# A change to a kernel

A Trainium2 kernel in raw Bass. Each change is traced through the code before it is run; then its result is given, and at the end why.

## The inputs

From the reference program:

~~~python
D_MODEL = 1024
BATCH = 1
SEQ = 128
DEPTH = 2
DEC_BATCH = 1
DEC_SEQ = 128
PAST_LEN = 128
F32 = jnp.float32
GRID_W = 64
HEAD_DIM = 64
HEADS_PER_GROUP = D_MODEL // (4 * HEAD_DIM)
MIX_WIDTH = 4 * HEADS_PER_GROUP * HEAD_DIM
WIN_HEADS = HEADS_PER_GROUP
WIN_KV_HEADS = WIN_HEADS // 2
WINDOW = 128
BLOCK = 128
DIFF_HEADS = HEADS_PER_GROUP
DIFF_HALF = HEAD_DIM // 2
MLA_HEADS = HEADS_PER_GROUP
MLA_Q_RANK = 3 * D_MODEL // 16
MLA_KV_RANK = D_MODEL // 8
MLA_NOPE = HEAD_DIM
MLA_ROPE = HEAD_DIM // 2
MLA_VDIM = HEAD_DIM
NA_HEADS = HEADS_PER_GROUP
NA_ROWS = 8
NA_COLS = 16
D_FF = ((8 * D_MODEL // 3 + 127) // 128) * 128
N_EXPERTS = 8
TOP_K = 2
D_FF_EXPERT = 7 * D_MODEL // 2
ROPE_THETA = 10000.0
EPS = 1e-6
NEG_INF = -1e30
DENSE_KEY_LIMIT = 2048
Q_BLOCK = 128
IN_WIDTH = sum(IN_SIZES)
kernel_name = 'hybrid_diffusion_parallel_heads_step'
~~~

The reference program's inputs, by name, type and shape:

~~~text
x_prompt: float32 [1, 128, 1024]
x_sample: float32 [1, 128, 1024]
cache_win_k: float32 [1, 2, 2, 128, 64]
cache_win_v: float32 [1, 2, 2, 128, 64]
cache_diff_k: float32 [1, 2, 4, 128, 64]
cache_diff_v: float32 [1, 2, 4, 128, 64]
cache_mla_ckv: float32 [1, 2, 128, 128]
cache_mla_kpe: float32 [1, 2, 128, 32]
cache_na_k: float32 [1, 2, 4, 128, 64]
cache_na_v: float32 [1, 2, 4, 128, 64]
c: float32 [1, 1024]
c_ctx: float32 [1024]
w_ada: float32 [2, 1024, 6144]
b_ada: float32 [2, 6144]
norm_mix_pre: float32 [2, 1024]
norm_mix_post: float32 [2, 1024]
norm_ffn_pre: float32 [2, 1024]
norm_ffn_post: float32 [2, 1024]
w_in: float32 [2, 1024, 2400]
w_o: float32 [2, 1024, 1024]
win_sink: float32 [2, 4]
diff_lq1: float32 [2, 32]
diff_lk1: float32 [2, 32]
diff_lq2: float32 [2, 32]
diff_lk2: float32 [2, 32]
diff_subln: float32 [2, 64]
mla_q_norm: float32 [2, 192]
mla_kv_norm: float32 [2, 128]
mla_wuq: float32 [2, 192, 384]
mla_wukv: float32 [2, 128, 512]
na_rpb: float32 [2, 4, 15, 31]
ffn_w_gate: float32 [1, 1024, 2816]
ffn_w_up: float32 [1, 1024, 2816]
ffn_w_down: float32 [1, 2816, 1024]
moe_router: float32 [1, 1024, 8]
moe_w_gate: float32 [1, 8, 1024, 3584]
moe_w_up: float32 [1, 8, 1024, 3584]
moe_w_down: float32 [1, 8, 3584, 1024]
~~~

## The kernel

This version passes the check below. Parts that the changes do not touch are left out, as marked.

~~~python
import math
from contextlib import ExitStack
import numpy as np
import concourse.bass as bass
from concourse import mybir
F32 = mybir.dt.float32
F32R = mybir.dt.float32r
I32 = mybir.dt.int32
ALU = mybir.AluOpType
ACT = mybir.ActivationFunctionType
AX = mybir.AxisListType.X
P = 128
D = 1024
KT = D // P
# ... lines 15 to 25 left out
UNIT = 2048
NRAW = 6
NSPL = 3
# ... lines 29 to 39 left out
KEYS = {"A": 0, "B0": 1, "B1": 2, "D": 3, "C": 5, "rope": 7}
QZ = {"A": 0, "B0": 1, "B1": 2, "D": 3, "C": 4, "rope": 5}
O_COL = {"A": 0, "B0": 256, "B1": 384, "C": 512, "D": 768}
# ... lines 43 to 45 left out
ITEMS = ["A", "B0", "B1", "D", "C"]
FIRST = [["A", "B0", "B1", "D", "K", "C1"], ["A", "B0", "B1", "D", "Dc", "K", "BM", "C1"]]
# ... lines 48 to 53 left out
PREP_BANK = [{"A": 0, "B0": 2, "B1": 4, "D": 0, "K": 6, "C1": 0},
             {"A": 1, "B0": 3, "B1": 5, "D": 1, "Dc": 3, "K": 1, "BM": 3, "C1": 6}]
SCALE = {"A": HD ** -0.5, "B0": 32 ** -0.5, "B1": 32 ** -0.5, "D": HD ** -0.5, "C": 96 ** -0.5}
# ... lines 57 to 92 left out
        else:
            units += win[:2] + ada(1, 2, 3, 8, 9, 10, 11) + win[2:]
        if l:
            units += ada(1, 12, 13, 14, 15) + wo[:2] + ada(1, 16) + wo[2:3] + ada(1, 17, 18, 19) + wo[3:] + ada(1, 20, 21, 22, 23)
        else:
            units += wo[:1] + ada(0, 12, 13, 14, 15, 16, 17, 18) + wo[1:2] + ada(0, 19, 20, 21) + wo[2:]
            units += ffn[:2] + ada(0, 22, 23) + ada(1, 4, 5, 6, 7) + ffn[2:29]
            units += ada(1, 0, 1) + ffn[29:]
    return units
STREAM = stream()
ADA = [u for u in STREAM if u[0] == "ada"]
SPLIT = [u for u in STREAM if u[0] != "ada"]
AT = {u: r for r, u in enumerate(STREAM)}
FFN_U = SPLIT.index(("ffn", 0, 0))
MOE_R, MOE_U = len(STREAM), len(SPLIT)
SECTIONS = [(l, k) for l in range(DEPTH) for k in (1, 0, 2, 3, 4, 5)]
ROW_BANK = {(0, 1): 0, (0, 0): 0, (1, 1): 2, (1, 0): 1}
COL_BANK = {(1, 0): 6, (0, 1): 1, (0, 0): 1, (0, 4): 6, (1, 4): 6, (1, 5): 7}
ITEM_ADA = [{0: 12, 1: 13, 2: 14, 3: 15, 4: 16, 5: 17, 8: 18, 9: 19}, {8: 16, 9: 17}]
OUT_ADA = [(20, 21), (18, 19)]
ITEM_COLS = [{2: (0, 2), 6: (0, 3)}, {0: (1, 2), 2: (1, 3)}]
def section_of(l, n):
    if l == 0 and n < 8:
        return (0, 1 - n // 2 % 2), 1 - n // 4, n in (4, 6), n in (1, 3)
    return (l, n // 4), n // 2 % 2, n % 4 == 0, n % 4 == 3
def section_end(l, k):
    return ada_end(0, 3 - 2 * k) if l == 0 and k < 2 else ada_end(l, 4 * k + 3)
def row_bank(m):
    return ROW_BANK.get(SECTIONS[m], 7)
def slot(c):
    if c < 9:
        return (c + 2) % 3
    if c == 9:
        return 0
    if c == FFN_U + 1:
        return 3
    if c <= FFN_U:
        return c % 3
    return (c + 2) % 3 if c < win_u(1, NWIN) else -c % 3
def prev_in_slot(c):
    for p in range(c - 1, c - 7, -1):
        if p >= 0 and slot(p) == slot(c):
            return p
    return None
def raw_of(c):
    return AT[SPLIT[c]] if c < MOE_U else c - MOE_U + MOE_R
def ada_end(l, n):
    return ADA.index(("ada", l, n)) + 1
def win_u(l, j):
    return SPLIT.index(("win", l, 0)) + 2 * j
def win_c(l, j, h):
    return SPLIT.index(("win", l, 2 * j + h))
def landed(r):
    def transfers(q):
        return 2 if q < MOE_R and STREAM[q][0] == "ffn" and (STREAM[q][2] < 2 or (STREAM[q][2] + 1) % 3 < 2 and STREAM[q][2] != 3 * NFF - 1) else 1
    return 16 * sum(transfers(q) for q in range(r % NRAW, r + 1, NRAW))
def half_count(q, h):
    return 2 * h + q + 1 if q < 2 else 2 * q + h + 1
def wo_u(l, j):
    return SPLIT.index(("wo", l, 0)) + 2 * j
def y0_count(l, which, j=0):
    return 3 if which else 3 * l + j + 1
def y1_end(l, which, j=0):
    return FFN_U + 3 * NFF if which else wo_u(l, j) + 2
def sq_count(l, which, s, j=0):
    return 6 * l + 4 * which + (s if which else 2 * j + s) + 1
def bcast_row(src, l, n, parts=P):
    return bass.AP(tensor=src.tensor, offset=l * n, ap=[[0, parts], [1, n]])
def program(nc, ins, outs):
    (x_prompt, x_sample, cwk, cwv, cdk, cdv, cckv, ckpe, cnk, cnv, c_lat, c_ctx, w_ada, b_ada,
     n_mix_pre, n_mix_post, n_ffn_pre, n_ffn_post, w_in, w_o, win_sink, lq1, lk1, lq2, lk2, subln,
     q_norm, kv_norm, wuq_d, wukv_d, rpb, fwg, fwu, fwd, router, mwg, mwu, mwd, consts) = ins
    (y_prompt, y_sample, nwk, nwv, ndk, ndv, nckv, nkpe, nnk, nnv) = outs
    with ExitStack() as ctx:
        def sb(name, shape, dt=F32):
            return ctx.enter_context(nc.sbuf_tensor(name, shape, dt))
        def sem(name):
            return ctx.enter_context(nc.semaphore(name))
        mod = sb("mod", [P, DEPTH, 6, KT, 2])
        small = sb("small", [P, 256])
# ... lines 173 to 190 stand in the diff
        mrow = sb("mrow", [P, 2, 512])
        assert nc.sbuf_base % BLOCK_B == 0, nc.sbuf_base
        REGION = 11904
        region_at = nc.sbuf_base
        region = sb("region", [P, REGION])
        def region_r(name, o, shape):
            return nc.alloc_sbuf_tensor_at(name, shape, F32R, offset=region_at + 4 * o)
        y_hi, y_lo = region_r("y_hi", 5120, [P, D]), region_r("y_lo", 9216, [P, D])
        back = region_r("back", 8704, [P, 2, P])
        w_hi4, w_lo4 = region_r("w_hi4", 2048, [P, UNIT]), region_r("w_lo4", 5120, [P, UNIT])
        cst = sb("cst", [P, C_N])
        mtmp = sb("mtmp", [P, KT, 2])
        bcol = sb("bcol", [P, DEPTH, 6, KT])
        gcol = sb("gcol", [P, 4, DEPTH, KT])
        stat = sb("stat", [P, 144])
        par = sb("par", [P, R_N])
        otmp = sb("otmp", [P, 256])
        sm = sb("sm", [P, 2, 32])
        lam = sb("lam", [P, 8])
        pos = sb("pos", [P, 2, 2, NE + 1])
        g_cols = sb("g_cols", [KT, 2, P])
        comb = sb("comb", [P, 2, NE + 1])
        flag = sb("flag", [P, 1], I32)
        from_row, to_row = sb("from_row", [P, NE], I32), sb("to_row", [P, NE], I32)
        h_dram = nc.dram_tensor("h_rows", (2 * P, D), F32, kind="Internal").ap()
        g_dram = [nc.dram_tensor(f"gate_rows{n}", (2, KT, P), F32, kind="Internal").ap() for n in range(2 * DEPTH)]
        y_dram = nc.dram_tensor("y_rows", (3 * P, D), F32, kind="Internal").ap()
        proj = [region[:, s * IN_W:(s + 1) * IN_W] for s in range(2)]
        o1 = 2 * IN_W
        keys = [region[:, o1 + 1024 * s:o1 + 1024 + 2048 * s] for s in range(2)]
        o2 = o1 + 3072
        v_mla = [region[:, o2 + 256 * s:o2 + 256 + 512 * s] for s in range(2)]
        bm = region[:, o2 + 768:o2 + 1280]
        vcache = region[:, o2 + 1280:o2 + 1280 + V_ALL]
        o3 = o2 + 1280 + V_ALL
        kcache = region[:, o3:o3 + K_N]
        wuq = region[:, o3 + K_N:o3 + K_N + 768]
        wukv = region[:, o3 + K_N + 768:o3 + K_N + 1280]
        assert o3 + K_N + 1280 <= REGION, o3 + K_N + 1280
        pt_sb = [proj[1][:, QB:QB + 512], proj[1][:, QD:QD + 512]]
        ct = [xn[:, s, 512:1024] for s in range(2)]
        hT = [region[:, D * s:D * (s + 1)] for s in range(2)]
        hrow = [region[:, 2048 + D * s:2048 + D * (s + 1)] for s in range(2)]
        sil = region[:, 4096:4608]
        hid = region[:, 4608:5120]
        acc = [region[:, 6144 + D * s:6144 + D * (s + 1)] for s in range(2)]
        pick = region[:, 8192:8448].rearrange("p (s c) -> p s c", s=2)
        pickw = region[:, 8448:8704].rearrange("p (s c) -> p s c", s=2)
        gate = region[:, 10240:10241]
        slot_in = region[:, 10248:10280].rearrange("p (s e c) -> p s e c", s=2, c=2)
        gates_e = region[:, 10280:10288]
        pick_all = region[:, 0:2048].rearrange("p (e s c) -> p e s c", e=NE, s=2)
        y_row, g_row = region[:, 5120:6144], region[:, 9216:10240]
        hTn = [region[:, o1 + D * s:o1 + D * (s + 1)] for s in range(2)]
        rt = region[:, 8960:9152].rearrange("p (a b) -> p a b", a=12)
        rtr = region[:, 9152:9216].rearrange("p (k e) -> p k e", k=KT)
        kp4 = [xn[:, 0, 384:512], xn[:, 1, 0:128], xn[:, 1, 128:256]]
        rows_c = region[0:16, 9000:9128]
        rows_s = region[0:16, 9128:9256]
        rows_g = region[0:64, 9256:9384]
        rows_b = region[0:96, 9384:9512]
        junk = region[:, 4096:5120]
        ps = ctx.enter_context(nc.psum_tensor("ps", [P, 8, 512], F32))
        def ident(n=P):
            return cst[0:n, C_ID:C_ID + n]
        def h_of(l, which):
            return hT if which else hTn
        raw_in = [sem(f"raw_in{i}") for i in range(NRAW)]
        hi_done, lo_done, hi_used, used = sem("hi_done"), sem("lo_done"), sem("unit_hi_used"), sem("unit_used")
        in_cst, in_tables, in_c, in_g = sem("in_cst"), sem("in_tables"), sem("in_c"), sem("in_g")
        in_x = [sem("in_x0"), sem("in_x1")]
        in_rtr = sem("in_rtr")
        in_layer = [sem("in_layer0"), sem("in_layer1")]
        cond_T, cond_ready = sem("cond_T"), sem("cond_ready")
        col_T = sem("col_T")
        fill_ready = sem("fill_ready")
        qz_zero, cond_silu, init_T, init_cols = sem("qz_zero"), sem("cond_silu"), sem("init_T"), sem("init_cols")
        ada_used, row_evac, mod_ready = sem("ada_unit_used"), sem("row_evac"), sem("mod_ready")
        win_mm0, y_mm0 = sem("win_s0_done"), sem("y_s0_done")
        nsq, nrs, nxn, nT, nhi, nlo = (sem(n) for n in ("norm_sq", "norm_rstd", "norm_rows", "norm_T", "norm_hi", "norm_lo"))
# ... lines 271 to 294 left out
        out_ctx = [sem("out_ctx0"), sem("out_ctx1")]
        out_x = sem("out_x")
        pool_step, act_step, dve_step = sem("pool_step"), sem("act_step"), sem("dve_step")
        NOUT = 8 * 16
        N_LAYER = (6 + 2 + 6 + 8 + 4) * 16
        def row_ps(m):
            return ps[:, row_bank(m), :]
        def col_ps(l, k):
            return ps[:, COL_BANK.get((l, k), 1), 0:16]
        def np_(s):
            return len(PREP[s])
        def nk_of(s):
            return P * (1 + s)
        def prep_copies(s, step, b):
            nk, k = nk_of(s), keys[s]
            def halves(i, src):
                return [(qz[64 * g:64 * g + 64, i, s, g:4:2, :],
                         ps[64 * g:64 * g + 64, b, src:src + 256].rearrange("p (r q) -> p r q", r=2)) for g in range(2)]
            def quarters(i):
                return [(qz[32 * j:32 * j + 32, i, s, j, :], ps[32 * j:32 * j + 32, b, 0:P]) for j in range(4)]
            def blocks(n, count=1):
                return k[:, KEYS[n] * nk:(KEYS[n] + count) * nk]
            def pairs(n, src, nks):
                return (blocks(n, 2).rearrange("p (r k) -> p r k", r=2)[:, :, nks:nks + src.shape[2]], src)
            if step == "A":
                return halves(QZ["A"], 0) + [(blocks("A"), ps[:, b, 256:256 + nk])]
            if step in ("B0", "B1"):
                return quarters(QZ[step]) + [(blocks(step), ps[:, b, P:P + nk])]
            if step == "D":
                return halves(QZ["D"], 0) + [pairs("D", ps[:, b, 256:512].rearrange("p (r k) -> p r k", r=2), 0)]
            if step == "Dc":
                return [pairs("D", ps[:, b, 0:256].rearrange("p (r k) -> p r k", r=2), P)]
            if step == "C1":
                return [(ct[s][0:96, 0:256], ps[0:96, b, 0:256]), (ct[s][:, 256:256 + nk], ps[:, b, 256:256 + nk])]
            if step == "K":
                return [(blocks("rope"), ps[:, b, 0:nk])]
            if step == "C2":
                return [(small[:, P * s:P * s + P].rearrange("p (a b d) -> p b a d", a=2, b=2),
                         ps[:, b, 256:384].rearrange("p (b a d) -> p b a d", a=2, b=2))] + halves(QZ["C"], 0)
            if step == "C3":
                return [pairs("C", ps[:, b, :].rearrange("p (r k) -> p r k", r=2)[:, :, 0:nk], 0)]
            if step == "C4":
                return [(v_mla[s][:, 0:2 * nk], ps[:, b, 0:2 * nk])]
            return quarters(QZ["rope"])
        def prep_bank(s, step):
            return PREP_BANK[s].get(step, 6)
        def prep_evac_wait(engine, l, s, step):
            t = 0 if (s, step) in FIRST_BY[0] + LATER_BY[0] else 1
            order = FIRST_BY[t] + LATER_BY[t]
            engine.wait_ge(prep_evac[t], len(order) * l + order.index((s, step)) + 1)
        def all_first_wait(engine, l):
            for t in range(2):
                engine.wait_ge(prep_evac[t], len(FIRST_BY[t] + LATER_BY[t]) * l + len(FIRST_BY[t]))
        def all_later_wait(engine, l):
            for t in range(2):
                engine.wait_ge(prep_evac[t], len(FIRST_BY[t] + LATER_BY[t]) * (l + 1))
        def out_view(s):
            return ps[:, 3, 256 * s:256 * s + 256]
        def T_bank(l, which, s):
            return 4 * s if l or which else 4 + 2 * s
        def o_T(s):
            return ps[:, 4 - 4 * s:6 - 4 * s, :]
        def proj_copies(s, j):
            src = ps[:, 2 + 2 * (j % 3) + s, :]
            o = WIN_N * j
            if j:
                return [(proj[s][:, o:o + WIN_N], src[:, 0:WIN_N])]
            return [(proj[s][:, 0:256].rearrange("p (r g d) -> p r g d", r=2, g=2),
                     src[:, 0:256].rearrange("p (g r d) -> p r g d", r=2, g=2)),
                    (proj[s][:, 256:WIN_N], src[:, 256:WIN_N])]
        def score_view(s):
            if s == 0:
                return ps[:, 2, :].rearrange("p (h k) -> p h k", h=4)
            return ps[:, 4:6, :].rearrange("p a (b k) -> p (a b) k", b=2)
        def probs(i):
            return probs_all[:, i // 2 % 2, i % 2, :, :]
        def head_at(it, n):
            return 2 * (n % 2) + n // 2 if it in ("C", "D") else n
        def width(u):
            return 4 * WIN_N if u < MOE_U and SPLIT[u][0] == "win" else UNIT
# ... lines 375 to 385 stand in the diff
            def slot_free(r):
                if r < NRAW:
                    return
                before = STREAM[r - NRAW] if r - NRAW < MOE_R else None
                if before is None:
                    sp.wait_ge(lo_done, r - NRAW - MOE_R + MOE_U + 1)
                elif before[0] == "ada":
                    sp.wait_ge(ada_used, ada_end(*before[1:]))
                else:
                    sp.wait_ge(lo_done, SPLIT.index(before) + 1)
            def fetch(slot, dst, src):
                sp.dma_start(dst, src).then_inc(raw_in[slot], 16)
            def rows4(r, src, rows0, cols, col0):
                slot_free(r)
                fetch(r % NRAW, raw[:, r % NRAW, 0:4 * cols].rearrange("p (k n) -> p k n", k=4),
                      src[rows0:rows0 + 512, col0:col0 + cols].rearrange("(k p) n -> p k n", p=P))
            def ffn_gu(slot, f, h):
                for i, w in enumerate((fwg, fwu)):
                    fetch(slot, raw[:, slot, :].rearrange("p (k n) -> p k n", k=4)[:, :, 256 * i:256 * i + 256],
                          w[0, 512 * h:512 * h + 512, 256 * f:256 * f + 256].rearrange("(k p) n -> p k n", p=P))
            def ffn_d(slot, f):
                fetch(slot, raw[:, slot, :].rearrange("p (t n) -> p t n", t=2),
                      fwd[0, bass.ds(256 * f, 256), :].rearrange("(t p) n -> p t n", p=P))
            def load(r):
                what, l, n = STREAM[r]
                if what == "ada":
                    rows4(r, w_ada[l], 512 * (n % 2), 512, 512 * (n // 2))
                elif what == "win":
                    rows4(r, w_in[l], 512 * (n % 2), WIN_N, WIN_N * (n // 2))
                elif what == "wo":
                    rows4(r, w_o[l], 512 * (n % 2), 512, 512 * (n // 2))
                else:
                    slot_free(r)
                    f, k = (n + 1) // 3, (n + 1) % 3
                    if n < 2:
                        ffn_gu(r % NRAW, 0, n)
                    elif n == 3 * NFF - 1:
                        ffn_d(r % NRAW, NFF - 1)
                    elif k < 2:
                        ffn_gu(r % NRAW, f, k)
                    else:
                        ffn_d(r % NRAW, f - 1)
            for r in range(MOE_R):
                load(r)
            def moe_gu(slot, w, e, j, h):
                fetch(slot, raw[:, slot, :].rearrange("p (k n) -> p k n", k=4),
                      w[0, bass.ds(e, 1), 512 * h:512 * h + 512, bass.ds(512 * j, 512)]
                      .rearrange("a (k p) n -> p (a k) n", p=P))
            def moe_d(slot, e, j, h):
                fetch(slot, raw[:, slot, :].rearrange("p (t n) -> p t n", t=2),
                      mwd[0, bass.ds(e, 1), bass.ds(512 * j + 256 * h, 256), :]
                      .rearrange("a (t p) n -> p (a t) n", p=P))
            def moe_pass(p):
                b = MOE_U + p * 42 * NE
                def free(t, c):
                    sp.wait_ge(lo_done, 6 * t + (c - NRAW + 1))
                def expert(e, first):
                    for k, w in ((0, mwg), (2, mwu)):
                        for h in range(2):
                            if first:
                                slot_free(raw_of(b + k + h))
                            else:
                                free(7 * e, b + k + h)
                            moe_gu(raw_of(b + k + h) % NRAW, w, e, 0, h)
                    def block(j, first):
                        for k, w in ((0, mwg), (2, mwu)):
                            for h in range(2):
                                c = b + 4 + k + h
                                if first:
                                    slot_free(raw_of(c))
                                else:
                                    free(7 * e + (j - 1), c)
                                moe_gu(raw_of(c) % NRAW, w, e, j, h)
                        for h in range(2):
                            c = b + 8 + h
                            if first:
                                slot_free(raw_of(c))
                            else:
                                free(7 * e + (j - 1), c)
                            moe_d(raw_of(c) % NRAW, e, j - 1, h)
# ... lines 466 to 487 left out
        def _(pool):
# ... lines 489 to 505 left out
            def norm_rstd(l, which, s):
                q = 4 * l + 2 * which + s
                pool.wait_ge(nsq, q + 1)
                rstd(stat[:, 3 * q + 2:3 * q + 3], stat[:, 3 * q:3 * q + 1], D * EPS, nrs)
            def post_half(l, s):
                o = 24 + 3 * (4 * l + s)
                pool.wait_ge(psq, sq_count(l, 0, s, 0))
                link(pool.tensor_scalar(stat[:, 120 + o // 3:121 + o // 3], stat[:, o:o + 1], D * EPS, None, ALU.add))
            def post_rstd(l, which, s):
# ... lines 515 to 517 left out
                if which:
                    rstd(stat[:, o + 2:o + 3], stat[:, o:o + 1], D * EPS, prs)
# ... lines 520 to 525 left out
            def gate_load(n, s):
# ... lines 527 to 530 left out
                pool.dma_start(xn[:, s, :], bass.AP(tensor=g_dram[n].tensor, offset=s * D, ap=[[0, P], [1, D]])).then_inc(g_in[s], 16)
            def layer_loads(l):
# ... lines 533 to 556 left out
                for qr in range(2):
                    for kr in range(2):
                        first = (l * 4 * RPB_R + kr - qr + 7) * RPB_C - (GRID_W - 1) + NA_COLS - 1
                        pool.dma_start(bm[64 * qr:64 * qr + 64, :].rearrange("p (h k) -> p h k", h=4)[:, :, 64 * kr:64 * kr + 64],
                                       bass.AP(tensor=rpb.tensor, offset=first,
# ... lines 562 to 570 left out
            for l in range(DEPTH):
# ... lines 572 to 576 left out
                pool.wait_ge(used, max(c for c in range(win_u(l, 0), win_u(l, NWIN)) if slot(c) == 2) + 1)
# ... lines 578 to 650 left out
        def _(act):
            split = [0]
# ... lines 653 to 659 left out
            def split_to(end):
                for u in range(split[0], end):
                    hi(0, u)
                split[0] = max(split[0], end)
# ... lines 664 to 703 left out
            def norm_hi(l, which, s, halves=(0, 1)):
                q = 4 * l + 2 * which + s
                for h in halves:
                    act.wait_ge(nh[h], q + 1)
                    act.activation(x_hi[:, s, 512 * h:512 * h + 512], h_of(l, which)[s][:, 512 * h:512 * h + 512],
# ... lines 709 to 716 left out
            def exps(l, i):
# ... lines 718 to 720 left out
                biased = it == "D" and s == 1
                for h in range(4):
                    src = probs(i)[:, h, 0:nk] if biased else score_view(s)[:, h, :]
                    last = act.activation(probs(i)[:, h, 0:nk], src, ACT.Exp, bias=sm[:, s, 4 + h:5 + h],
# ... lines 725 to 761 left out
            def ffn():
# ... lines 763 to 765 left out
                def h_round(f):
                    act.wait_ge(f_T, f + 1)
                    act.activation(h_hi[:, :], ps[:, 0, :], ACT.Copy).then_inc(f_hi, 1)
# ... lines 769 to 780 left out
                split[0] = FFN_U + 2 + 3 * (NFF - 1)
# ... lines 782 to 796 left out
            def gathered_hi(n):
                for h in range(2):
                    act.wait_ge(m_gath, 2 * n + (h + 1))
                    act.activation(x_hi[:, 0, 512 * h:512 * h + 512], ps[:, 4 + h, :], ACT.Copy).then_inc(m_xhi, 1)
            def moe(p):
# ... lines 802 to 805 left out
                def h_round(n):
                    act.wait_ge(m_T, n + 1)
                    act.activation(h_hi[:, :], ps[:, 0, :], ACT.Copy).then_inc(m_hi, 1)
# ... lines 809 to 875 left out
            for l in range(DEPTH):
# ... lines 877 to 948 left out
                for s in range(2):
                    act.wait_ge(oT, 2 * l + s + 1)
                    act.activation(x_hi[:, s, :].rearrange("p (a b) -> p a b", a=2), o_T(s), ACT.Copy).then_inc(o_hi, 1)
# ... lines 952 to 990 left out
        def _(dve):
            steps, split = [0], [0]
# ... lines 993 to 1002 left out
            def split_to(end):
                for u in range(split[0], end):
                    lo(0, u)
                split[0] = max(split[0], end)
            def b2(v, n):
                return v.unsqueeze(2).to_broadcast([P, v.shape[1], n])
            dve.memset(h_hi[:, :].bitcast(F32), 0.0).then_inc(fill_ready, 1)
# ... lines 1010 to 1014 left out
            def init_columns():
                dve.wait_ge(init_T, 1)
                dve.tensor_scalar(gcol[:, :, :, :], ps[:, 2, 0:64].rearrange("p (a l k) -> p a l k", a=4, l=DEPTH), math.sqrt(D), None, ALU.mult)
# ... lines 1018 to 1052 left out
            def norm_lo(l, which, s, halves=(0, 1)):
                q = 4 * l + 2 * which + s
                for h in halves:
                    n = slice(512 * h, 512 * h + 512)
                    dve.wait_ge(nhi, half_count(q, h))
                    dve.tensor_sub(x_lo[:, s, n], h_of(l, which)[s][:, n], x_hi[:, s, n]).then_inc(nlo, 1)
# ... lines 1059 to 1100 left out
            def soft_pre(l, i):
# ... lines 1102 to 1106 left out
                if it == "D" and s == 1:
                    pv = probs(i)
# ... lines 1109 to 1123 left out
            def soft_diff(l, i):
# ... lines 1125 to 1131 left out
                for h in range(2):
                    last = dve.scalar_tensor_tensor(out=probs(i)[:, 2 * h, 0:nk], in0=probs(i)[:, 2 * h + 1, 0:nk],
                                                    scalar=sm[:, s, 24 + h:25 + h], in1=probs(i)[:, 2 * h, 0:nk],
# ... lines 1135 to 1171 left out
            def out_lo(l, s):
                dve.wait_ge(o_hi, 2 * l + s + 1)
                dve.tensor_sub(x_lo[:, s, :].rearrange("p (a b) -> p a b", a=2), o_T(s),
                               x_hi[:, s, :].rearrange("p (a b) -> p a b", a=2)).then_inc(o_lo, 1)
# ... lines 1176 to 1190 left out
            def ffn():
# ... lines 1192 to 1195 left out
                def h_rest(f):
                    dve.wait_ge(f_hi, f + 1)
                    dve.tensor_sub(h_lo[:, :], ps[:, 0, :], h_hi[:, :]).then_inc(f_lo, 1)
# ... lines 1199 to 1210 left out
                split[0] = FFN_U + 2 + 3 * (NFF - 1)
# ... lines 1212 to 1275 left out
            def gathered_lo(n):
                for h in range(2):
                    dve.wait_ge(m_xhi, 2 * n + (h + 1))
                    dve.tensor_sub(x_lo[:, 0, 512 * h:512 * h + 512], ps[:, 4 + h, :],
                                   x_hi[:, 0, 512 * h:512 * h + 512]).then_inc(m_xlo, 1)
            def moe(p):
# ... lines 1282 to 1286 left out
                def h_rest(n):
                    dve.wait_ge(m_hi, n + 1)
                    dve.tensor_sub(h_lo[:, :], ps[:, 0, :], h_hi[:, :]).then_inc(m_lo, 1)
# ... lines 1290 to 1357 left out
            for l in range(DEPTH):
# ... lines 1359 to 1418 left out
                for step in ("A", "B0", "B1", "D"):
# ... lines 1420 to 1489 left out
        def _(pe):
# ... lines 1491 to 1515 left out
            def xcols(s, k):
                return x_hi[:, s, P * k:P * k + P], x_lo[:, s, P * k:P * k + P]
            def fill(n):
                for _ in range(n):
                    pe.matmul(ps[:, 3, :], h_hi[:, 0:P], h_hi[:, :], start=True, stop=True, skip_group_check=True)
# ... lines 1521 to 1569 left out
            def prep(l, s, step):
# ... lines 1571 to 1595 left out
                elif step == "D":
# ... lines 1597 to 1638 left out
            def item_scores(l, i):
# ... lines 1640 to 1649 left out
                for group in ((0, 2), (1, 3)) if s else ((0,), (1,), (2,), (3,)):
                    for n in group:
                        h = head_at(it, n)
                        m = 2 * (h % 2) + h // 2 if it == "A" else h
                        k = nk * (KEYS[it] + (h // 2 if it in ("C", "D") else 0))
# ... lines 1655 to 1660 left out
            def item_T(l, i):
# ... lines 1662 to 1673 left out
                for kb in range(1 + i % 2):
                    for h in range(2 if pairs else 4):
                        last = pe.transpose(ps[:, kb, cols(h, P)], probs(i)[:, 2 * h if pairs else h, cols(kb, P)], ident())
                last.then_inc(pT, 1)
            def item_out(l, i):
# ... lines 1679 to 1686 left out
                for n in range(2 if it in ("B0", "B1") else 4):
# ... lines 1688 to 1691 left out
                    elif it == "D":
# ... lines 1693 to 1702 left out
            def attention(l):
# ... lines 1704 to 1715 left out
                prep(l, 0, "D")
                prep(l, 1, "D")
# ... lines 1718 to 1771 left out
            def dense():
# ... lines 1773 to 1781 left out
                def down(t, c, f, first=False, final=False):
                    pe.wait_ge(f_hi, f + 1)
                    pe.wait_ge(f_lo, f + 1)
                    products(t, c, [(ps[:, 2 + 2 * s + n, :], h_hi[:, 256 * s + P * r:256 * s + P * r + P],
                                     h_lo[:, 256 * s + P * r:256 * s + P * r + P], slice(1024 * r + 512 * n, 1024 * r + 512 * n + 512),
# ... lines 1787 to 1821 left out
                for s in range(2):
                    last = products_of(s, c, [(ps[:, 2 + 2 * s + n, :], h_hi[:, 256 * s + P * r:256 * s + P * r + P],
                                               h_lo[:, 256 * s + P * r:256 * s + P * r + P],
# ... lines 1825 to 1852 left out
            def moe(p):
# ... lines 1854 to 1896 left out
                def down(t, c, n, first=False, final=False):
                    pe.wait_ge(m_hi, n + 1)
                    pe.wait_ge(m_lo, n + 1)
                    for h in range(2):
                        products(t, c + h, [(ps[:, 2 + q, :], h_hi[:, cols(2 * h + r, P)], h_lo[:, cols(2 * h + r, P)],
# ... lines 1902 to 1904 left out
                def down_last(t, c, n):
                    pe.wait_ge(m_hi, n + 1)
                    pe.wait_ge(m_lo, n + 1)
                    for q in range(2):
                        for h in range(2):
                            pe.wait_ge(hi_done, 6 * t + (c + h + 1))
                            for r in range(2):
                                w, f = slice(1024 * r + 512 * q, 1024 * r + 512 * q + 512), cols(2 * h + r, P)
                                pe.matmul(ps[:, 2 + q, :], h_hi[:, f], split_hi(c + h, w), start=False, stop=False, skip_group_check=True)
                                last = pe.matmul(ps[:, 2 + q, :], h_lo[:, f], split_hi(c + h, w), start=False, stop=False, skip_group_check=True)
# ... lines 1915 to 1917 left out
                            for r in range(2):
                                w, f = slice(1024 * r + 512 * q, 1024 * r + 512 * q + 512), cols(2 * h + r, P)
                                last = pe.matmul(ps[:, 2 + q, :], h_hi[:, f], split_lo(c + h, w), start=False, stop=h == r == 1, skip_group_check=True)
# ... lines 1921 to 2068 left out
_OUTS = [(1, P, D), (1, P, D), (1, DEPTH, 2, P, HD), (1, DEPTH, 2, P, HD), (1, DEPTH, 4, P, HD), (1, DEPTH, 4, P, HD),
# ... lines 2070 to 2084 left out
~~~

## The check

Each version is built for the chip and then run in the instruction-level simulator with its race detector on. The run must end, and the outputs must be finite and agree with the reference within bounds. A version can fail by a data race, a semaphore race, a deadlock, NaN or inf, wrong values, a read of memory that it has not written, or a refusal by the build. The simulator fills memory that was never written with NaN and refuses most reads of bytes that still belong to an earlier tile.

## Change 1, to the kernel above

~~~diff
--- before.py
+++ after.py
@@ -173,18 +173,22 @@
         sb("fill", [P, 32])
         assert nc.sbuf_base % BLOCK_B == 0, nc.sbuf_base
         raw = sb("raw", [P, NRAW, UNIT])
-        w_hi = sb("w_hi", [P, NSPL - 1, UNIT], F32R)
-        w_lo = sb("w_lo", [P, NSPL - 1, UNIT], F32R)
+        w_at = nc.sbuf_base
+        sb("split", [P, 2 * (NSPL - 1) * UNIT + 8])
+        w_hi = [nc.alloc_sbuf_tensor_at(f"w_hi{i}", [P, UNIT], F32R, offset=w_at + 4 * i * (UNIT + 1)) for i in range(2)]
+        w_lo = [nc.alloc_sbuf_tensor_at(f"w_lo{i}", [P, UNIT], F32R, offset=w_at + 8 * (UNIT + 1) + 4 * i * (UNIT + 2)) for i in range(2)]
         qz_at = nc.sbuf_base
         qz = sb("qz", [P, 6, 2, 4, P])
-        w_hi3 = nc.alloc_sbuf_tensor_at("w_hi3", [P, UNIT], F32R, offset=qz_at)
-        w_lo3 = nc.alloc_sbuf_tensor_at("w_lo3", [P, UNIT], F32R, offset=qz_at + 4 * UNIT)
+        w_hi3 = nc.alloc_sbuf_tensor_at("w_hi3", [P, UNIT], F32R, offset=qz_at + 32)
+        w_lo3 = nc.alloc_sbuf_tensor_at("w_lo3", [P, UNIT], F32R, offset=qz_at + 4 * UNIT + 256)
+        sb("pad", [P, 504 - 8])
+        h_hi = sb("h_hi", [P, 512], F32R)
+        h_lo = sb("h_lo", [P, 512], F32R)
+        sb("pad_x", [P, 4])
         x_hi_at = nc.sbuf_base
         x_hi = sb("x_hi", [P, 2, D], F32R)
         probs_all = nc.alloc_sbuf_tensor_at("probs", [P, 2, 2, 4, 256], F32, offset=x_hi_at)
         x_lo = sb("x_lo", [P, 2, D], F32R)
-        h_hi = sb("h_hi", [P, 512], F32R)
-        h_lo = sb("h_lo", [P, 512], F32R)
         x = sb("x", [P, 2, D])
         xn = sb("xn", [P, 2, D])
         cond = sb("cond", [P, KT, 2, CG])
@@ -375,11 +379,11 @@
         def split_hi(c, n):
             if slot(c) == 3:
                 return w_hi4[:, n]
-            return w_hi[:, slot(c), n] if slot(c) < 2 else w_hi3[:, n]
+            return w_hi[slot(c)][:, n] if slot(c) < 2 else w_hi3[:, n]
         def split_lo(c, n):
             if slot(c) == 3:
                 return w_lo4[:, n]
-            return w_lo[:, slot(c), n] if slot(c) < 2 else w_lo3[:, n]
+            return w_lo[slot(c)][:, n] if slot(c) < 2 else w_lo3[:, n]
         block = ctx.enter_context(nc.Block())
         @block.sync
         def _(sp):
~~~

### Trace

1. The diff, hunk by hunk.
- `w_hi`, `w_lo` (each `[P, 2, UNIT]`) become two lists of `[P, UNIT]` views over one allocation `split` of 2*2*2048+8 words, at offsets from `w_at`.
- `w_hi3` moves to `qz_at + 32`, and `w_lo3` to `qz_at + 4 * UNIT + 256`.
- `pad` (496 words) follows `qz`. `h_hi` and `h_lo` move in front of `x_hi`. `pad_x` (4 words) follows them.
- `split_hi` and `split_lo` index the lists. No semaphore, wait or PSUM bank changes.

2. Do the four views in `split` overlap or leave it? The byte ranges from `w_at` are:
- `w_hi0` is 0..8192.
- `w_hi1` starts at 4*2049 = 8196 and ends at 16388.
- `w_lo0` starts at 8*2049 = 16392 and ends at 24584.
- `w_lo1` starts at 16392 + 4*2050 = 24592 and ends at 32784.

`split` holds 8200*4 = 32800 bytes. The ranges are disjoint and inside it.

3. Are starts such as 8196 legal? The Trainium skill's SBUF page asks for a start at a multiple of the element size. F32R is 4 bytes and every start is a multiple of 4, so this closes. The 16-byte line only concerns speed.

4. Do the index forms still agree? `w_hi[slot(c)][:, n]` is reached only for slots 0 and 1, and the list has two entries. A slice `n` gives `[P, len]`, as `w_hi[:, slot(c), n]` did. Slot 3 goes to `w_hi4` and slot 2 to `w_hi3`. The printed readers all use `split_hi(c + h, w)` and `split_lo(c + h, w)`. The bodies of `hi` and `lo` are left out.

5. Does `assert nc.sbuf_base % BLOCK_B == 0` after `mrow` still hold? The net growth is 32 + 1984 + 16 = 2032 bytes as written. If allocations round to 32 bytes, `pad_x` takes 32 and the growth is 2048. `BLOCK_B` and the rounding are not printed. `pad_x` only makes sense with rounding, and a sum of exactly 2048 fits a power-of-two block. No fault is shown here.

6. Space: growth is 2 KiB. `C_N`, `R_N` and `CG` are left out, so the total cannot be formed.

7. Aliases near `x_hi`: `probs_all` has 2*2*4*256*4 = 16384 bytes at `x_hi_at`. `x_hi` has 8192 bytes and `x_lo` follows directly with 8192. Moving `h_hi` and `h_lo` before `x_hi_at` keeps that pair adjacent, so if allocations round to 32 bytes `probs` still ends where `x_lo` ends. `h_hi` is still filled by `dve.memset(h_hi[:, :].bitcast(F32), 0.0).then_inc(fill_ready, 1)`. No printed alias reaches the old place of `h_hi`.

8. The slot 2 views over `qz`. One index of `qz` is 2*4*128*4 = 4096 bytes and the whole is 24576.
- `w_hi3` was 0..8192 and is now 32..8224.
- `w_lo3` was 8192..16384 and is now 8448..16640.

The two stay disjoint. `w_hi3` now enters index 2 (`B1`) by 32 bytes. `w_lo3` enters index 4 by 256 bytes, that is `qz[:, 4, 0, 0, 0:64]`, which belongs to `QZ["C"]` with s = 0. That is a new overlap.

9. Which units reach those 256 bytes? `width(u)` is `4 * WIN_N` for win units. `IN_SIZES` is unprinted, but the head constants give 512 + 768 + 352 + 768 = 2400 columns. Five groups of 480 would give 1920 words, and then `w_lo3` ends at 8448 + 7680 = 16128, still inside index 3. Under that width only full 2048-word units (wo, ffn, moe) in slot 2 touch index 4.

10. Layer 0: is item C of s = 0 read before a wo unit lands there? With ten win units, wo is c = 10..13 and c % 3 gives slots 1, 2, 0, 1, so unit 11 is in slot 2. `stream()` puts `wo[1:2]` after `ada(0, ..., 18)`, and `ITEM_ADA[0]` ties ada 18 to item 8. The items run in pairs over s (`biased = it == "D" and s == 1`, `1 + i % 2`), so item 8 is C with s = 0, the only reader of the spilled bytes. Unit 11 therefore follows work of item 8 in the stream. This suggests an order, but `split_to` calls in attention are left out.

11. Layer 1: 33 ffn units occupy 14..46, win 47..56 and wo 57..60. With `-c % 3`, unit 58 is in slot 2. Here `wo[:2]` comes before `ada(1, 16)`, which belongs to item 8. The raw bytes of unit 58 can thus land before the C scores. The old layout allowed its low part after item D, since index 3 was its last. Whether the DVE splits it before or after `soft_pre` of item 8 is decided in lines left out. The question stays open as a possible race.

12. The zeros in `qz`: `halves` writes partitions 64g..64g+63 for heads g, g+2 only, so the spilled head 0 needs zeros on partitions 64..127. After layer 0, ffn units in slot 2 (c = 14, for one) leave finite weight remainders there. In layer 1 the Pool waits `pool.wait_ge(used, max(... slot(c) == 2) + 1)`. The following fill and its range are left out. A fill over all six indices restores the zeros. A fill over 0:4 would leave wrong scores for C.

13. `w_hi3` into `B1` by 32 bytes: index 2 was already overlaid by `w_lo3`, so any fill of the overlaid part covers it. A high split released after B0 alone would collide. The guarding wait is left out, so nothing printed breaks it.

14. Weighing. The list views, operand starts and `probs` alias close by arithmetic. The riskiest new access is the low write of a slot 2 wo unit into `qz[:, 4, 0, 0, 0:64]`. It could race with the C scores in layer 1 (first in rank), or leave nonzero bytes (second). Win units probably do not reach it. No printed line shows either failure. The forecast leans narrowly to a pass.

Verdict before the run: it passes the check (chance of passing: 56 in 100).

### Result

The version was refused by the build.

~~~text
AssertionError: SBUF tensor w_hi1_50 offset=75780 not aligned to 32
  line 2086, in kernel: program(nc, ins, outs)
  line 178, in program: w_hi = [nc.alloc_sbuf_tensor_at(f"w_hi{i}", [P, UNIT], F32R, offset=w_at + 4 * i * (UNIT + 1)) for i in range(2)]
~~~

## Trying a fix

The build refuses `w_hi1_50`, the second view of the `w_hi` list, because offset 75780 is not aligned to 32. With i = 1 the new line adds 4 * (UNIT + 1) = 8196 bytes, so `w_at` is 67584, a multiple of 32, and 8196 leaves 4 over. The stagger in words of `w_hi` and `w_lo` set this off. The `w_lo` starts 16392 and 24592 would leave 8 and 16. A repair can keep distinct staggers in steps of 32 bytes: 8, 16 and 32 words give starts 8224, 16448 and 24704, ending at 32896 bytes. `split` therefore needs 32 extra words, and `pad` gives back 24, which keeps the later base. `pad_x`, 16 bytes, is the same slip if allocations are not rounded. The starts over `qz` are already multiples of 32.

~~~diff
--- before.py
+++ after.py
@@ -175,15 +175,15 @@
         raw = sb("raw", [P, NRAW, UNIT])
         w_at = nc.sbuf_base
-        sb("split", [P, 2 * (NSPL - 1) * UNIT + 8])
-        w_hi = [nc.alloc_sbuf_tensor_at(f"w_hi{i}", [P, UNIT], F32R, offset=w_at + 4 * i * (UNIT + 1)) for i in range(2)]
-        w_lo = [nc.alloc_sbuf_tensor_at(f"w_lo{i}", [P, UNIT], F32R, offset=w_at + 8 * (UNIT + 1) + 4 * i * (UNIT + 2)) for i in range(2)]
+        sb("split", [P, 2 * (NSPL - 1) * UNIT + 32])
+        w_hi = [nc.alloc_sbuf_tensor_at(f"w_hi{i}", [P, UNIT], F32R, offset=w_at + 4 * i * (UNIT + 8)) for i in range(2)]
+        w_lo = [nc.alloc_sbuf_tensor_at(f"w_lo{i}", [P, UNIT], F32R, offset=w_at + 8 * (UNIT + 8) + 4 * i * (UNIT + 16)) for i in range(2)]
         qz_at = nc.sbuf_base
         qz = sb("qz", [P, 6, 2, 4, P])
         w_hi3 = nc.alloc_sbuf_tensor_at("w_hi3", [P, UNIT], F32R, offset=qz_at + 32)
         w_lo3 = nc.alloc_sbuf_tensor_at("w_lo3", [P, UNIT], F32R, offset=qz_at + 4 * UNIT + 256)
-        sb("pad", [P, 504 - 8])
+        sb("pad", [P, 504 - 32])
         h_hi = sb("h_hi", [P, 512], F32R)
         h_lo = sb("h_lo", [P, 512], F32R)
-        sb("pad_x", [P, 4])
+        sb("pad_x", [P, 8])
         x_hi_at = nc.sbuf_base
         x_hi = sb("x_hi", [P, 2, D], F32R)
~~~

All four starts become multiples of 32, stay disjoint and fill `split` exactly. The growth is 128 + 1888 + 32 = 2048 bytes with or without rounding, so the `BLOCK_B` assertion likely holds as the change intended. The main risk is hidden by the refusal: `w_lo3` still enters the C queries by 256 bytes and `w_hi3` enters B1 by 32, and the waits that guard them are left out. That, and the unknown space total, keep the odds moderate. Chance of passing: 62 in 100.

The patched version read memory that it had not written, or went out of bounds.

~~~text
RuntimeError: Attempt to read data for sbuf tensor qz (id: 15) accessed memory that's potentially conflicting with
  - w_lo3_54 (line 183, 
~~~

### A second try, on top of the first

The first try cured the alignment: the build passes, and a fault that the refusal hid now shows. The message, cut after "line 183,", says that a read of `qz` meets bytes possibly held by `w_lo3_54`. At `qz_at + 4 * UNIT + 256` a full `w_lo3` spans 8448..16640, while index 4 of `qz`, the C queries, starts at 16384. Indices 0 to 3 were overlaid before and passed, so the likely read is of these 256 bytes, set off by the moved `w_lo3` line. Trace steps 8 and 11 name that overlap. A repair of the layout must end `w_lo3` at 16384, and can keep `w_hi3` at or before 8192, without losing the stagger. Moving `qz` up by 256 bytes, at the cost of `pad`, leaves both views at their addresses.

~~~diff
--- before.py
+++ after.py
@@ -178,9 +178,10 @@
         w_hi = [nc.alloc_sbuf_tensor_at(f"w_hi{i}", [P, UNIT], F32R, offset=w_at + 4 * i * (UNIT + 8)) for i in range(2)]
         w_lo = [nc.alloc_sbuf_tensor_at(f"w_lo{i}", [P, UNIT], F32R, offset=w_at + 8 * (UNIT + 8) + 4 * i * (UNIT + 16)) for i in range(2)]
+        sb("pad_q", [P, 64])
         qz_at = nc.sbuf_base
         qz = sb("qz", [P, 6, 2, 4, P])
-        w_hi3 = nc.alloc_sbuf_tensor_at("w_hi3", [P, UNIT], F32R, offset=qz_at + 32)
-        w_lo3 = nc.alloc_sbuf_tensor_at("w_lo3", [P, UNIT], F32R, offset=qz_at + 4 * UNIT + 256)
-        sb("pad", [P, 504 - 32])
+        w_hi3 = nc.alloc_sbuf_tensor_at("w_hi3", [P, UNIT], F32R, offset=qz_at - 224)
+        w_lo3 = nc.alloc_sbuf_tensor_at("w_lo3", [P, UNIT], F32R, offset=qz_at + 4 * UNIT)
+        sb("pad", [P, 504 - 96])
         h_hi = sb("h_hi", [P, 512], F32R)
         h_lo = sb("h_lo", [P, 512], F32R)
~~~

Relative to `qz`, `w_hi3` spans -224..7968, inside `pad_q` and indices 0 and 1, and `w_lo3` spans 8192..16384, as in the passing kernel. No view reaches an index it did not reach there, so the existing waits cover the overlaps. The 256 bytes of `pad_q` come out of `pad`, so `x_hi` and everything behind it stay put. The remaining risk is a left-out alias or count tied to the old layout. Chance of passing: 86 in 100.

The patched version passed the check.

The pass confirms starts at multiples of 32 and both slot 2 views inside the extent they had over `qz` in the passing kernel; the patched version was not run on a chip. The patch cures both faults, adds no wait, and gives up the 4, 8 and 16 byte shifts for 32, 64 and 128. "must end `w_lo3` at 16384" is too strict: at or before it. The four views do not "fill `split` exactly": only the last end meets the end of `split`, and gaps of 32, 32 and 64 bytes lie between them. Most of the waits on the bytes shared with `qz` are in lines left out, so that they cover these overlaps rests on the two passing runs. The `w_hi3` move and `pad_x` were not tested alone.

## Why change 1 failed

An SBUF tensor placed by `nc.alloc_sbuf_tensor_at` as in this kernel needs an offset that is a multiple of 32, as the message puts it. Before the change `w_hi` and `w_lo` were single `sb(...)` allocations, with no offset written by hand, so the builder chose their bases.

The refusal hid a second fault. The simulator refuses most reads of bytes that a tensor placed over the same memory may still hold. Before the change `w_lo3` ended exactly where index 4 of `qz` begins, so a full unit in slot 2 never touched the C queries. Shifting it by 256 bytes broke that, and no wait or fill was added for the new overlap. Putting both slot 2 views back inside their old extent over `qz` let the version pass. The message is cut and gives no byte range, so it is inferred from the layout that the refused bytes were those of index 4. Which read was refused, in which layer, and whether it met a split still pending or remainders left behind, the runs do not show.

On a chip. The build refuses this version, so no program exists and nothing reaches a chip.

The trace in hindsight. Step 3 went wrong. It asked about "starts such as 8196" and closed with "every start is a multiple of 4, so this closes". Step 14 repeated the error when it counted the operand starts among the points that "close by arithmetic". The element-size rule of the SBUF page governs where an operand may start. Whether the builder accepts a tensor's base is a separate test, and none was made.

The code gave a hint. The placed tensors printed in the kernel before the change add 0, `4 * UNIT`, or `4 * o` with o = 5120, 9216, 8704 or 2048 to their bases, all multiples of 32. Step 5 considered 32-byte rounding for `pad_x` and did not carry it to the new offsets.

Step 8 found the overlap of `w_lo3` with index 4 of `qz`, and steps 11 and 12 named two ways for it to fail. Step 14 ranked it first among the risks and still leaned to a pass because no printed line showed the failure. The first try left it in place and was stopped by a conflict between `qz` and `w_lo3`. The patched version ends `w_lo3` at index 4 and passes.

To carry over. When a change places SBUF tensors with `alloc_sbuf_tensor_at`, reduce each offset modulo 32 apart from the operand's element alignment, and check that a shifted view covers no part of another tensor that the existing waits and fills did not already guard, or add what guards it; a stagger can be kept by moving the overlaid tensor instead.
